# A change to a kernel

A Trainium2 kernel in raw Bass. Each change is traced through the code before it is run; then its result is given, and at the end why.

## The inputs

From the reference program:

~~~python
D_MODEL = 2048
BATCH = 1
SEQ = 256
DEPTH = 1
DEC_BATCH = 8
DEC_SEQ = 1
PAST_LEN = 2048
PAGE_SIZE = 128
HEAD_DIM = 64
ATT_W = D_MODEL // 4
RWKV_W = (3 * D_MODEL) // 8
CONV_W = D_MODEL - ATT_W - RWKV_W
ATT_HEADS = ATT_W // HEAD_DIM
RWKV_HEADS = RWKV_W // HEAD_DIM
W_LORA = 64
A_LORA = 64
G_LORA = 128
RWKV_PROJ = 3 * RWKV_W + W_LORA + A_LORA + G_LORA
MIX_PROJ = 3 * ATT_W + RWKV_PROJ + 3 * CONV_W
D_FF = ((8 * D_MODEL) // 3 + 255) // 256 * 256
CONV_K = 3
DILATION_GROUPS = ((128, 1), (512, 4), (2048, 16))
SWA_BUF = 2048
NORM_EPS = 1e-6
RWKV_GN_EPS = 64e-5
kernel_name = "hybrid_rwkv7_dilated_swa_shortconv_step"
~~~

The reference program's inputs, by name, type and shape:

~~~text
x_prompt: float32 [1, 256, 2048]
x_sample: float32 [8, 1, 2048]
cache_swa_k: float32 [1, 8, 2048, 8, 64]
cache_swa_v: float32 [1, 8, 2048, 8, 64]
state_wkv: float32 [1, 8, 12, 64, 64]
state_shift: float32 [1, 8, 2560]
state_conv: float32 [1, 8, 2, 768]
ffn1_norm: float32 [1, 2048]
ffn1_w_gate: float32 [1, 2048, 5632]
ffn1_w_up: float32 [1, 2048, 5632]
ffn1_w_down: float32 [1, 5632, 2048]
mix_norm: float32 [1, 2048]
w_in: float32 [1, 2048, 6400]
q_norm: float32 [1, 64]
k_norm: float32 [1, 64]
rwkv_mu: float32 [1, 2560]
rwkv_w0: float32 [1, 768]
rwkv_w2: float32 [1, 64, 768]
rwkv_a0: float32 [1, 768]
rwkv_a2: float32 [1, 64, 768]
rwkv_g2: float32 [1, 128, 768]
rwkv_k_k: float32 [1, 768]
rwkv_k_a: float32 [1, 768]
rwkv_r_k: float32 [1, 12, 64]
rwkv_ln_w: float32 [1, 768]
rwkv_ln_b: float32 [1, 768]
conv_w: float32 [1, 3, 768]
conv_b: float32 [1, 768]
w_out: float32 [1, 2048, 2048]
ffn2_norm: float32 [1, 2048]
ffn2_w_gate: float32 [1, 2048, 5632]
ffn2_w_up: float32 [1, 2048, 5632]
ffn2_w_down: float32 [1, 5632, 2048]
~~~

## The kernel

This version passes the check below. Parts that the changes do not touch are left out, as marked.

~~~python
from contextlib import ExitStack
import numpy as np
import concourse.bass as bass
from concourse import mybir
F32 = mybir.dt.float32
F32R = mybir.dt.float32r
U32 = mybir.dt.uint32
ACT = mybir.ActivationFunctionType
ALU = mybir.AluOpType
AX = mybir.AxisListType
P = 128
D = 2048
FF = 5632
MIX = 6400
T = 256
NB = 8
N = T + NB
KT = D // P
FT = FF // P
MT = MIX // P
CK = 4
CW = 2 * P
RING = 4
RW = 768
RT = RW // P
H = 12
C = 64
# ... lines 28 to 33 left out
GU_PER, DN_PER, IN_PER, OUT_PER = 8, 12, 4, 4
GU1 = 0
DN1 = GU1 + GU_PER * FT // 2
IN = DN1 + DN_PER * KT // 2
# ... lines 38 to 44 stand in the diff
VB = dict(w0=0, a0=6, kk=12, ka=18, rk=24, lnw=30, lnb=36, cw=42, cb=60, qn=66, kn=67)
def slope(h):
    return float(2.0 ** (-8.0 * (h + 1) / 8))
def tables():
# ... lines 49 to 52 left out
    mult = ((dist >= 0) & (dist <= SPAN)).astype(np.float32)
# ... lines 54 to 56 left out
    ident = np.eye(P, dtype=np.float32)
# ... lines 58 to 62 left out
    for s in (1, 2, 4, 8, 16, 32):
        up = (r // s % 2 == 0) & (c // s == r // s + 1)
        lo = (c // s % 2 == 0) & (r // s == c // s + 1)
# ... lines 66 to 82 left out
def build(nc, t, o):
# ... lines 84 to 86 left out
    def at(name, shape, dt, off):
        placed[name] = off
        return nc.alloc_sbuf_tensor_at(name, shape, dt, offset=base + off)
# ... lines 90 to 93 left out
    M0 = 66048
    hH = at("hH", [P, FT, N], F32R, M0)
    hL = at("hL", [P, FT, N], F32R, M0 + 46464)
    xH = at("xH", [P, KT, N], F32R, M0 + 92928)
    xL = at("xL", [P, KT, N], F32R, M0 + 109824)
    E0 = M0 + 126720
# ... lines 100 to 106 left out
    rs = at("rs", [P, N], F32, K0)
    sd = at("sd", [P, N], F32, K0 + 1056)
    vcol = at("vcol", [P, 2, 68], F32, K0 + 2112)
    cb = at("cb", [P, 2 * P], F32, K0 + 2656)
# ... lines 111 to 113 left out
    ident, blk = cb[:, 0:P], cb[:, P:2 * P]
# ... lines 115 to 119 left out
    yss = at("yss", [NB, 2, CW], F32, M0 + 92928 + 4096)
    yf = at("yf", [P, 2, 2, N], F32, M0 + 92928 + 6144)
    mixH = at("mixH", [P, KT, N], F32R, M0)
    mixL = at("mixL", [P, KT, N], F32R, M0 + 16896)
# ... lines 124 to 138 stand in the diff
    sc = at("sc", [P, 8, 384], F32, A0 + 11264)
# ... lines 140 to 147 stand in the diff
    pS = at("pS", [P, 3, 2, 32], F32, A0 + 37376)
    osm = at("osm", [P, 64], F32, A0 + 38144)
    sa = at("sa", [32, 2, 385], F32, E0 + 8448)
    calb = at("calb", [32, 768], F32, E0 + 11552)
    pex = at("pex", [32, 2, 64], F32, E0 + 5632)
    psf = at("psf", [P, 32], F32, E0 + 5504)
    shc = at("shc", [P, 180], F32, E0 + 4224)
    qkc = at("qkc", [P, 96], F32, E0 + 4960)
    shT = at("shT", [P, 20, NB], F32, E0)
# ... lines 157 to 160 left out
    cgat = at("cgat", [96, 50], F32, E0 + 3680)
    smal = at("smal", [96, 66], F32, E0 + 3936)
    G = RT * N * 4
# ... lines 164 to 169 left out
    L0 = F0 + G
    sw = at("sw", [P, RT, N], F32, L0)
    lc = at("lc", [P, RT, N], F32, L0 + G)
    aa = at("aa", [P, RT, N], F32, L0 + 2 * G)
    kk = at("kk", [P, RT, N], F32, L0 + 3 * G)
    t1 = at("t1", [P, RT, N], F32, L0 + 4 * G)
    t2 = at("t2", [P, RT, N], F32, L0 + 5 * G)
# ... lines 177 to 187 stand in the diff
    Qbd = at("Qbd", [P, H, P], F32, L0 + 12288)
    Zc = at("Zc", [P, H, C], F32, L0 + 18432)
    Xc = at("Xc", [P, H, C], F32, L0 + 21504)
    Qc = at("Qc", [P, H, C], F32, L0 + 24576)
# ... lines 192 to 199 left out
    ps = ctx.enter_context(nc.psum_tensor("ps", [P, 8, 512], F32))
    sems = {}
    def S(name):
        if name not in sems:
            sems[name] = ctx.enter_context(nc.semaphore(name))
        return sems[name]
# ... lines 206 to 210 left out
    views = {n: w_view(n) for n in ("ffn1_w_gate", "ffn1_w_up", "ffn1_w_down", "w_in", "w_out",
# ... lines 212 to 214 left out
    def load(sp, view, k0, nk, pair, first, per, i, k, fresh=False):
        if not fresh:
            sp.wait_ge(S("tail_made"), number(first, per, i, k) - RING + 1)
        sp.dma_start(raw[:, k % RING, 0:nk, :], view[:, k0:k0 + nk, bass.ds(pair * CW, CW)]
                     ).then_inc(S(f"landed{k % RING}"), 16)
    def head(act, nk, first, per, i, k, fresh=False):
        act.wait_ge(S(f"landed{k % RING}"), i * (16 * (per // RING)) + 16 * (first // RING + k // RING + 1))
        if not fresh:
            act.wait_ge(S("chunk_used"), number(first, per, i, k) - RING + 1)
        nc.scalar.activation(wH[:, k % RING, 0:nk, :], raw[:, k % RING, 0:nk, :], ACT.Copy
                             ).then_inc(S("head_made"), 1)
    def tail(dve, nk, first, per, i, k):
        dve.wait_ge(S("head_made"), number(first, per, i, k) + 1)
        nc.vector.tensor_tensor(wL[:, k % RING, 0:nk, :], raw[:, k % RING, 0:nk, :],
                                wH[:, k % RING, 0:nk, :].bitcast(F32), ALU.subtract
                                ).then_inc(S("tail_made"), 1)
    def products(pe, vH, vL, k0, nk, bank, start, stop, first, per, i, k):
        pe.wait_ge(S("tail_made"), number(first, per, i, k) + 1)
        for q in range(nk):
            for half in range(2):
                cols = slice(half * P, half * P + P)
                out = ps[:, bank + half, 0:N]
                a, b = start and q == 0, stop and q == nk - 1
                nc.tensor.matmul(out, wH[:, k % RING, q, cols], vH[:, k0 + q, :], start=a, stop=False)
                nc.tensor.matmul(out, wH[:, k % RING, q, cols], vL[:, k0 + q, :], start=False, stop=False)
                last = nc.tensor.matmul(out, wL[:, k % RING, q, cols], vH[:, k0 + q, :], start=False, stop=b)
        last.then_inc(S("chunk_used"), 1)
    def two(ap):
        return ap[:].unsqueeze(1).broadcast_to([P, 2, N])
# ... lines 244 to 263 left out
    def x_add(dve, w, q, bank, factor, used):
        dve.wait_ge(S("chunk_used"), used)
# ... lines 266 to 279 left out
    def norm_reciprocal(dve, w):
        dve.wait_ge(S("norm_root"), w + 1)
        nc.vector.reciprocal(rs[:], sd[:]).then_inc(S("norm_ready"), 1)
        dve.wait_ge(S("norm_ready"), w + 1)
    def gate_scale(dve, u, first, p):
        dve.wait_ge(S("chunk_used"), first + 4 + p * GU_PER)
        nc.vector.tensor_tensor(gt[:], ps[:, 0:2, 0:N], two(rs), ALU.mult).then_inc(S("gate_scaled"), 1)
# ... lines 287 to 289 left out
    def hidden(dve, u, first, p):
        dve.wait_ge(S("chunk_used"), first + GU_PER + p * GU_PER)
        nc.vector.tensor_tensor(ut[:], ps[:, 2:4, 0:N], two(rs), ALU.mult).then_inc(S("up_scaled"), 1)
# ... lines 293 to 295 left out
    def hidden_head(act, u, p):
        act.wait_ge(S("hidden_made"), FT // 2 * u + 1 + p)
        nc.scalar.activation(hH[:, bass.ds(p * 2, 2), :], hf[:], ACT.Copy).then_inc(S("hidden_head"), 1)
    def hidden_tail(dve, u, p):
        dve.wait_ge(S("hidden_head"), FT // 2 * u + 1 + p)
        nc.vector.tensor_tensor(hL[:, bass.ds(p * 2, 2), :], hf[:], hH[:, bass.ds(p * 2, 2), :].bitcast(F32),
                                ALU.subtract).then_inc(S("hidden_tail"), 1)
    FFN = ((0, GU1, DN1, "ffn1"), (1, GU2, DN2, "ffn2"))
    def sp_ffn(sp, u, gu, dn, name):
        def step(i, fresh=False):
            for k in range(GU_PER):
                load(sp, views[name + ("_w_gate" if k < 4 else "_w_up")], CK * (k % 4), CK, i, gu, GU_PER, i, k,
                     fresh=fresh and k < RING)
        step(0, fresh=u == 0)
        with sp.Fori(1, FT // 2) as i:
            step(i)
# ... lines 312 to 317 stand in the diff
                load(sp, views[name], CK * k, CK, i, first, 4, i, k)
# ... lines 319 to 348 left out
        for jj in range(2):
            down(0, jj, jj == 0)
        for jj in range(2 * u):
# ... lines 352 to 357 left out
    def stage_y(act, q, slot):
# ... lines 359 to 363 left out
        nc.scalar.activation(yss[:, slot, :], ps[0:NB, 2 * slot + 1, 0:CW], ACT.Copy).then_inc(S("y_staged"), 1)
    def act_in(act):
        for k in range(4):
            head(act, CK, IN, IN_PER, 0, k)
        squares_and_heads(act, 1, KT // 2 - 1, 1)
        for k in range(4):
            head(act, CK, IN + 4, IN_PER, 0, k)
# ... lines 371 to 379 stand in the diff
            9: [lambda: act_root(act, 1)],
# ... lines 381 to 383 left out
            18: [lambda: act_probs(act, 1)],
# ... lines 385 to 391 stand in the diff
                part()
# ... lines 393 to 439 left out
        for jj in range(2):
            down(0, jj, jj == 0)
        for jj in range(2 * u):
# ... lines 443 to 448 left out
    def y_add(dve, q, slot, used):
        dve.wait_ge(S("chunk_used"), used)
        if not early(q):
            dve.wait_ge(S("y_turned"), q - 1)
# ... lines 453 to 461 stand in the diff
            tail(dve, CK, IN, IN_PER, 0, k)
        x_add(dve, 1, KT // 2 - 1, 6, 0.5, IN)
        x_tails(dve, 1, KT // 2 - 1)
        for k in range(4):
            tail(dve, CK, IN + 4, IN_PER, 0, k)
        norm_reciprocal(dve, 1)
        project(dve, 0, 0)
# ... lines 469 to 479 stand in the diff
            9: [lambda: dve_norm(dve, 1), lambda: dve_sample_columns(dve)],
# ... lines 481 to 487 left out
            18: [lambda: dve_turned_probs(dve, 1), lambda: dve_key_scores(dve, (5,))],
# ... lines 489 to 497 stand in the diff
            for part in beside.get(i, []):
# ... lines 499 to 537 left out
        for jj in range(2):
            down(0, jj, jj == 0)
        for jj in range(2 * u):
# ... lines 541 to 556 left out
    def pe_in(pe):
# ... lines 558 to 561 left out
        for k in range(4):
            products(pe, xH, xL, CK * k, CK, 2, k == 0, k == 3, IN + 4, IN_PER, 0, k)
        for k in range(4):
# ... lines 565 to 577 stand in the diff
            10: [lambda: pe_sample_rows(pe)],
# ... lines 579 to 581 left out
            17: [lambda: pe_turn_probs(pe, 1)],
# ... lines 583 to 593 stand in the diff
            for part in beside.get(i, []):
# ... lines 595 to 601 left out
        for jj in range(2):
# ... lines 603 to 606 left out
    def pool_squares(pool, w):
        def add(q, slot):
            pool.wait_ge(S("squares_made"), 8 * w + 1 + q)
            pool.wait_ge(S("squares_added"), 8 * w + q)
            nc.gpsimd.tensor_tensor(acc[:], acc[:], sq[:, slot, :, :], ALU.add).then_inc(S("squares_added"), 1)
# ... lines 612 to 627 left out
        for jj in range(2):
# ... lines 629 to 631 left out
    def act_start(act):
        act.dma_start(cb[:], t["c_base"]).then_inc(S("base_in"), 16)
# ... lines 634 to 640 left out
    def sp_start(sp):
        xp = t["x_prompt"][0].rearrange("(b p) f -> p b f", p=P)
        sp.dma_start(xin[:], xp).then_inc(S("x_in"), 16)
# ... lines 644 to 658 left out
    def pe_start(pe):
        pe.wait_ge(S("base_in"), 16)
        pe.wait_ge(S("vectors_a_in"), 64)
        nc.tensor.transpose(ps[:, 0, 0:68], vrowa[:], ident[0:68, 0:68]).then_inc(S("vectors_a_turned"), 1)
# ... lines 663 to 682 left out
    pu, pb, pc = pj[:, 32:38], pj[:, 38:44], pj[:, 44:50]
    def vec(name, j=0, n=1):
        return vcol[:, 1, VB[name] + j:VB[name] + j + n]
    def spread(ap, n):
        return ap.unsqueeze(2).broadcast_to([P, ap.shape[1], n])
    chain = [0]
    def link(ins, dve):
        chain[0] += 1
        ins.then_inc(S("vector_step"), 1)
        dve.wait_ge(S("vector_step"), chain[0])
    def linked(instrs, dve):
        for ins in instrs:
# ... lines 695 to 773 stand in the diff
        pe.wait_ge(S("vectors_b_in"), 16 * 13)
        nc.tensor.transpose(ps[:, 4, 0:68], vrowb[:], ident[0:68, 0:68]).then_inc(S("vectors_b_turned"), 1)
# ... lines 776 to 792 left out
    def pe_sample_rows(pe):
        pe.wait_ge(S("kv_rows"), 1)
        pe.wait_ge(S("qkv_columns"), 1)
        nc.tensor.transpose(ps[0:96, 4, 0:P], qkc[:], ident).then_inc(S("qkv_turned"), 1)
# ... lines 797 to 927 left out
        mult = catt[:, 384:768][:, cols].unsqueeze(1).broadcast_to([P, 8, w])
# ... lines 929 to 937 left out
    def dve_key_scores(dve, seqs):
# ... lines 939 to 943 left out
        if seqs[-1] == NB - 1:
            dve.wait_ge(S("key_scores"), NB)
    def dve_sample_max(dve):
# ... lines 947 to 953 left out
        v.tensor_scalar(smal[0:32, 2:4], smal[0:32, 0:2], -1.0, None, ALU.mult).then_inc(S("sample_max"), 1)
    def dve_sample_probs(dve):
# ... lines 956 to 964 left out
        v.tensor_copy(pex[:], sa[:, :, 384:385].broadcast_to([32, 2, C])).then_inc(S("self_probs"), 1)
    def dve_turned_sample_probs(dve):
        dve.wait_ge(S("sample_turned"), 1)
        nc.vector.tensor_copy(pS[:].rearrange("p g a m -> p (g a m)"), ps[:, 7, 0:192]
                              ).then_inc(S("sample_columns"), 1)
    def dve_split_attention(dve):
        v = nc.vector
        dve.wait_ge(S("values_used"), NB)
# ... lines 973 to 984 left out
        v.tensor_tensor(mixL[:, 0:4, T:N], oo.rearrange("p (b j) -> p j b", b=NB),
                        mixH[:, 0:4, T:N].bitcast(F32), ALU.subtract).then_inc(S("sample_split"), 1)
    def pool_attention(pool):
        pool.dma_start(cgat[:], t["c_gather"]).then_inc(S("gather_in"), 16)
# ... lines 989 to 994 stand in the diff
        pool.dma_start(q_dram, qkr[0:32, :]).then_inc(S("queries_out"), 16)
        def rows(cache, b, dst, s):
            src = t[cache][0, b].rearrange("s h e -> s (h e)")
# ... lines 998 to 1038 left out
        pool.wait_ge(S("sample_split"), 1)
# ... lines 1040 to 1067 stand in the diff
        for m in range(18):
# ... lines 1069 to 1080 left out
        for n, src in ((1, t2), (2, t2)):
# ... lines 1082 to 1084 left out
            for j in range(RT):
                last = nc.tensor.matmul(ps[:, j, 0:N], blk, src[:, j, :], start=True, stop=True)
            last.then_inc(S("head_sums"), 1)
        pe.wait_ge(S("sample_vectors"), 6)
        for q in range(3):
# ... lines 1090 to 1099 stand in the diff
        nc.scalar.activation(pj[:, 31, :], pj[:, 31, :], ACT.Sigmoid).then_inc(S("lora_bent"), 1)
        act.wait_ge(S("mixed"), 20)
        for m in range(18):
            j = m % 6
            act.wait_ge(S("gates_made"), m + 1)
            src = ps[:, m % 8, 0:N]
            if m < 6:
                ins = nc.scalar.activation(sw[:, j, :], src, ACT.Sigmoid, bias=vec("w0", j))
            elif m < 12:
                ins = nc.scalar.activation(aa[:, j, :], src, ACT.Sigmoid, bias=vec("a0", j))
            else:
                ins = nc.scalar.activation(gg[:, j, :], src, ACT.Copy)
            ins.then_inc(S("gates_out"), 1)
# ... lines 1113 to 1121 left out
        ex(svec[:, 1, :].rearrange("p (b j) -> p j b", b=NB), sw[:, :, T:N], ACT.Exp, scale=-DECAY
           ).then_inc(S("sample_vectors"), 1)
# ... lines 1124 to 1135 stand in the diff
            v.tensor_tensor(dif[:, :, T:N], shT[:], px[:, :, T:N], ALU.subtract),
        ], dve)
        for j in [18, 19] + list(range(18)):
            v.scalar_tensor_tensor(px[:, j, :], dif[:, j, :], vcol[:, 0, VA["mu"] + j:VA["mu"] + j + 1],
                                   px[:, j, :], ALU.mult, ALU.add).then_inc(S("mixed"), 1)
# ... lines 1141 to 1143 left out
        for j in range(RT):
            v.tensor_scalar(t1[:, j, :], pkr[:, j, :], vec("kk", j), None, ALU.mult).then_inc(S("kk_raw"), 1)
# ... lines 1146 to 1150 left out
        v.tensor_tensor(aT[:, :, 0:T], lc[:, :, 0:T], sw[:, :, 0:T], ALU.subtract).then_inc(S("decay_logs"), 1)
# ... lines 1152 to 1157 left out
        instrs = [v.tensor_tensor(bT[:], kk[:], aa[:], ALU.mult)]
# ... lines 1159 to 1166 left out
        def smp(q):
            return svec[:, q, :].rearrange("p (b j) -> p j b", b=NB)
        v.tensor_scalar(smp(0), kk[:, :, T:N], -1.0, None, ALU.mult).then_inc(S("sample_vectors"), 1)
        for q, src in ((2, bT[:, :, T:N]), (3, pkr[:, :, T:N]), (4, pr[:, :, T:N]), (5, pvr[:, :, T:N])):
            v.tensor_copy(smp(q), src).then_inc(S("sample_vectors"), 1)
# ... lines 1172 to 1174 left out
        v.scalar_tensor_tensor(aT[:, :, 0:T], kk[:, :, 0:T], -1.0, aT[:, :, 0:T], ALU.mult, ALU.mult
                               ).then_inc(S("decayed"), 1)
        v.tensor_tensor(bT[:, :, 0:T], bT[:, :, 0:T], t1[:, :, 0:T], ALU.mult).then_inc(S("decayed"), 1)
# ... lines 1178 to 1206 stand in the diff
        a = cm[:, m:m + 1, :].unsqueeze(1)
        return (a.bitcast(U32) if bits else a).broadcast_to([P, 2, RT, C])
# ... lines 1209 to 1216 left out
    def feat(h):
# ... lines 1218 to 1224 stand in the diff
                pe.wait_ge(S("chunk_y"), 3)
                pe.wait_ge(S("chunk_state"), 2)
            for x, src in enumerate((pvr, bT, pkr)):
# ... lines 1228 to 1230 left out
            pe.wait_ge(S("tokens_staged"), 3 * blk2 + 3)
# ... lines 1232 to 1243 left out
            pe.wait_ge(S("grams_out"), 6 * blk2 + 1)
            grams(0, pkr, pr)
            pe.wait_ge(S("grams_out"), 6 * blk2 + 6)
            pe.wait_ge(S("x_blocks"), 10 * blk2 + 2)
            for n, lv in enumerate(LEVELS):
# ... lines 1249 to 1251 left out
                pe.wait_ge(S("level_q_out"), 5 * blk2 + n + 1)
# ... lines 1253 to 1255 left out
                if n < 4:
                    pe.wait_ge(S("level_qbd_out"), 2 * (4 * blk2 + n + 1))
# ... lines 1258 to 1260 left out
                    pe.wait_ge(S("x_blocks"), 2 * (5 * blk2 + n + 2))
                pe.wait_ge(S("z_level"), 5 * blk2 + n + 1)
# ... lines 1263 to 1268 left out
            for cp in range(2):
# ... lines 1270 to 1272 left out
                if n:
                    pe.wait_ge(S("chunk_state"), n)
                    pe.wait_ge(S("chunk_av_out"), 2 * blk2 + 2)
# ... lines 1276 to 1281 left out
                    pe.wait_ge(S("chunk_av_out"), 1)
# ... lines 1283 to 1288 stand in the diff
                        last = nc.tensor.matmul(ps[feat(h), 6, h // 2 * C:h // 2 * C + C], ST[feat(h), h // 2, :],
# ... lines 1290 to 1302 left out
                    last = nc.tensor.matmul(out, tok[R, 0, d], Ark[R, pos(h), :], start=False, stop=True)
# ... lines 1304 to 1309 stand in the diff
        for j in range(RT):
            last = nc.tensor.matmul(ps[:, j, 0:N], blk, pvr[:, j, :], start=True, stop=True)
# ... lines 1312 to 1317 left out
    def act_chunks(act):
        cp = nc.scalar.activation
        for blk2 in range(2):
            act.wait_ge(S("tokens_turned"), blk2 + 1)
# ... lines 1322 to 1324 left out
            act.wait_ge(S("x_level"), 5 * blk2 + 1)
            for a in range(2):
                r = slice(a * C, a * C + C)
                cp(Xbd[r, :, r], Xc[r, :, :], ACT.Copy).then_inc(S("x_blocks"), 1)
            for n in range(4):
                act.wait_ge(S("level_q_out"), 5 * blk2 + n + 1)
                for a in range(2):
                    r = slice(a * C, a * C + C)
                    cp(Qbd[r, :, r], Qc[r, :, :], ACT.Copy).then_inc(S("level_qbd_out"), 1)
                act.wait_ge(S("x_level"), 5 * blk2 + n + 2)
# ... lines 1335 to 1340 stand in the diff
        cp(bT[:], pvr, ACT.Square).then_inc(S("group_squares"), 1)
# ... lines 1342 to 1344 left out
        cp(mixH[:, 4:10, :], pvr, ACT.Copy).then_inc(S("rwkv_head"), 1)
    def dve_chunks(dve):
        v = nc.vector
        dve.wait_ge(S("masks_in"), 16)
        for blk2 in range(2):
            g = 5 * blk2
            i64 = cm[:, 0, :].unsqueeze(1).broadcast_to([P, H, C])
            if blk2 == 0:
                dve.wait_ge(S("blocks_cleared"), 3)
# ... lines 1354 to 1358 left out
            for a in range(2):
                r = slice(a * C, a * C + C)
                v.tensor_tensor(split(Abd[r, :, r]), region(1)[r], mask(SL)[r], ALU.mult).then_inc(S("grams_out"), 1)
# ... lines 1362 to 1364 left out
            for n in range(5):
# ... lines 1366 to 1368 left out
                v.copy_predicated(split(Zc[:]), mask(6 + 2 * n, True), region(1)).then_inc(S("z_level"), 1)
# ... lines 1370 to 1375 stand in the diff
                v.tensor_copy(split(Fc[R]), region(r)[R]).then_inc(S("chunk_av_out"), 1)
            for cp in range(2):
                n = 2 * blk2 + cp
                R = slice(cp * C, cp * C + C)
                if n:
                    dve.wait_ge(S("chunk_as"), n)
                    dve.wait_ge(S("chunk_av_out"), 2 * blk2 + 2)
                    v.tensor_tensor(split(Fc[R]), region(0)[R], split(Fc[R]), ALU.add).then_inc(S("chunk_f_out"), 1)
# ... lines 1384 to 1397 left out
                if n:
                    dve.wait_ge(S("chunk_y"), 2 * n)
# ... lines 1400 to 1405 stand in the diff
        dve.wait_ge(S("group_root"), 1)
        link(v.reciprocal(bT[:], bT[:]), dve)
        link(v.tensor_tensor(pvr, pvr, bT[:], ALU.mult), dve)
# ... lines 1409 to 1411 left out
        v.tensor_tensor(pvr, pvr, gg[:], ALU.mult).then_inc(S("rwkv_made"), 1)
# ... lines 1413 to 1426 left out
    @block.sync
# ... lines 1428 to 1434 stand in the diff
    def _(act):
# ... lines 1436 to 1445 stand in the diff
    @block.vector
    def _(dve):
# ... lines 1448 to 1458 stand in the diff
    @block.tensor
    def _(pe):
# ... lines 1461 to 1467 stand in the diff
    @block.gpsimd
    def _(pool):
        pool_start(pool)
# ... lines 1471 to 1477 stand in the diff
        pool_last(pool)
    ctx.close()
_INS = ['x_prompt', 'x_sample', 'cache_swa_k', 'cache_swa_v', 'state_wkv', 'state_shift', 'state_conv',
# ... lines 1481 to 1508 left out
~~~

## The check

Each version is built for the chip and then run in the instruction-level simulator with its race detector on. The run must end, and the outputs must be finite and agree with the reference within bounds. A version can fail by a data race, a semaphore race, a deadlock, NaN or inf, wrong values, a read of memory that it has not written, or a refusal by the build. The simulator fills memory that was never written with NaN and refuses most reads of bytes that still belong to an earlier tile.

## Change 1, to the kernel above

~~~diff
--- before.py
+++ after.py
@@ -38,7 +38,6 @@
 OUT = IN + IN_PER * MT // 2
 GU2 = OUT + OUT_PER * KT // 2
 DN2 = GU2 + GU_PER * FT // 2
-BESIDE = 7
 DN_KT = [4] * 8 + [3] * 4
 DN_K0 = [sum(DN_KT[:k]) for k in range(DN_PER)]
 VA = dict(ffn1=0, mix=16, ffn2=32, mu=48)
@@ -124,15 +123,12 @@
     A0 = M0
     PB = M0 + 40128
     pj = at("pj", [P, MT, N], F32, PB)
-    Q0 = M0 + 92928
-    crow = at("crow", [16, RW], F32, Q0)
-    srow = at("srow", [NB, 20 * P], F32, Q0 + 3072)
-    zc = at("zc", [P, RT, T + 2], F32, Q0 + 13312)
-    yc = at("yc", [P, RT, N], F32, Q0 + 19520)
-    zs = at("zs", [P, RT, 3, NB], F32, Q0 + 25856)
-    zo = at("zo", [P, 10, RT], F32, Q0 + 26432)
+    crow = at("crow", [96, P], F32, E0 + 1664)
+    srow = at("srow", [80, 2, P], F32, E0 + 640)
+    zs = at("zs", [P, RT, 3, NB], F32, A0 + 38400)
+    zo = at("zo", [P, 10, RT], F32, A0 + 38976)
     zoT = at("zoT", [60, P], F32, E0 + 6144)
-    ctmp = at("ctmp", [P, RT, NB], F32, Q0 + 27168)
+    ctmp = at("ctmp", [P, RT, NB], F32, A0 + 39232)
     so = at("so", [P, 2, P], F32, E0 + 6656)
     kv = at("kv", [P, 4, 512], F32, A0)
     catt = at("catt", [P, 768], F32, A0 + 8192)
@@ -140,8 +136,8 @@
     rq = at("rq", [P, 8, N], F32, A0 + 23552)
     qkr = at("qkr", [96, P], F32, A0 + 32000)
     kb = [at("kb0", [P, 3, 512], F32, A0 + 23552),
-          at("kb1", [P, 3, 512], F32, PB + 52800 - 12288),
-          at("kb2", [P, 3, 512], F32, PB + 52800 - 6144)]
+          at("kb1", [P, 3, 512], F32, PB + 32 * N * 4 - 12288),
+          at("kb2", [P, 3, 512], F32, PB + 32 * N * 4 - 6144)]
     vb = at("vb", [P, 2, 3, 512], F32, A0 + 11264)
     qb = at("qb", [P, 2, 512], F32, A0 + 32512)
     ss = at("ss", [P, 3, 2, NB, 4], F32, A0 + 36608)
@@ -177,11 +173,11 @@
     lora = at("lora", [P, 2, RW], F32, M0 + 4224)
     dif = at("dif", [P, 20, N], F32, L0)
     rst = at("rst", [P, T], F32, E0 + 12544)
-    S1 = at("S1", [96, C, C], F32, L0)
-    S2 = at("S2", [96, C, C], F32, L0 + 16384)
-    sT = at("sT", [96, 3, P], F32, L0 + 32768)
-    sv = at("sv", [96, 6, C], F32, L0 + 34304)
-    ycat = at("ycat", [96, 2, C], F32, L0 + 35840)
+    S1 = at("S1", [96, C, C], F32, 16384)
+    S2 = at("S2", [96, C, C], F32, 32768)
+    sT = at("sT", [96, 3, P], F32, M0 + 4224)
+    sv = at("sv", [96, 6, C], F32, M0 + 5760)
+    ycat = at("ycat", [96, 2, C], F32, M0 + 7296)
     cm = at("cm", [P, 16, C], F32, E0 + 8448)
     Abd = at("Abd", [P, H, P], F32, L0)
     Xbd = at("Xbd", [P, H, P], F32, L0 + 6144)
@@ -312,6 +308,11 @@
         with sp.Fori(0, KT // 2) as i:
             for k in range(DN_PER):
                 load(sp, views[name + "_w_down"], DN_K0[k], DN_KT[k], i, dn, DN_PER, i, k)
+    def sp_in(sp):
+        for lo, hi, shift in ((0, 6, 0), (6, 15, 10), (15, 25, -9)):
+            with sp.Fori(lo, hi) as i:
+                for k in range(4):
+                    load(sp, views["w_in"], CK * k, CK, i + shift, IN, IN_PER, i, k)
     def sp_square(sp, name, pairs, first):
         with sp.Fori(0, pairs) as i:
             for k in range(4):
@@ -371,9 +372,6 @@
         norm_root(act, 1)
         for k in range(4):
             head(act, CK, IN + 8, IN_PER, 0, k)
-        with act.Fori(3, BESIDE) as i:
-            for k in range(4):
-                head(act, CK, IN, IN_PER, i, k)
         beside = {
             7: [lambda: act_squares(act)],
             8: [lambda: act_root(act, 0)],
@@ -385,7 +383,7 @@
             19: [lambda: act_attended(act)],
             21: [lambda: act_sample_exp(act)],
         }
-        for i in range(BESIDE, MT // 2):
+        for i in range(3, MT // 2):
             for k in range(4):
                 head(act, CK, IN, IN_PER, i, k)
             for part in beside.get(i, []):
@@ -453,9 +451,12 @@
         nc.vector.scalar_tensor_tensor(yf[:, slot, :, :], ps[:, 4 + 2 * slot:6 + 2 * slot, 0:N], 0.5,
                                        xr[:, bass.ds(q * 2, 2), :], ALU.mult, ALU.add
                                        ).then_inc(S("x_ready"), 1)
+    def column_pair(q):
+        return q if q < 6 else q + 10 if q < 15 else q - 9
     def project(dve, q, bank):
         dve.wait_ge(S("chunk_used"), IN + IN_PER + q * IN_PER)
-        nc.vector.tensor_tensor(pj[:, bass.ds(q * 2, 2), :], ps[:, bank:bank + 2, 0:N], two(rs), ALU.mult
+        c = 2 * column_pair(q)
+        nc.vector.tensor_tensor(pj[:, c:c + 2, :], ps[:, bank:bank + 2, 0:N], two(rs), ALU.mult
                                 ).then_inc(S("projected"), 1)
     def dve_in(dve):
         for k in range(4):
@@ -469,11 +470,6 @@
         for k in range(4):
             tail(dve, CK, IN + 8, IN_PER, 0, k)
         project(dve, 1, 2)
-        with dve.Fori(0, (BESIDE - 3) // 2) as i:
-            for jj in range(2):
-                for k in range(4):
-                    tail(dve, CK, IN + 12 + 4 * jj, 8, i, k)
-                project(dve, i * 2 + (2 + jj), 2 * jj)
         beside = {
             7: [lambda: dve_vectors(dve)],
             8: [lambda: dve_norm(dve, 0)],
@@ -489,9 +485,11 @@
             19: [lambda: dve_key_scores(dve, (6, 7))],
             20: [lambda: dve_sample_max(dve)],
             21: [lambda: dve_sample_probs(dve)],
-            22: [lambda: dve_turned_sample_probs(dve)],
+            22: [lambda: dve_turned_sample_probs(dve), lambda: dve_conv_rows(dve), lambda: dve_conv_in(dve)],
+            23: [lambda: dve_conv_taps(dve)],
+            24: [lambda: dve_conv_samples(dve)],
         }
-        for i in range(BESIDE, MT // 2):
+        for i in range(3, MT // 2):
             for k in range(4):
                 tail(dve, CK, IN, IN_PER, i, k)
             project(dve, i - 1, 2 * ((i - 1) % 2))
@@ -565,13 +563,8 @@
             if k == 0:
                 pe.wait_ge(S("projected"), 1)
             products(pe, xH, xL, CK * k, CK, 0, k == 0, k == 3, IN + 8, IN_PER, 0, k)
-        with pe.Fori(0, (BESIDE - 3) // 2) as i:
-            for jj in range(2):
-                pe.wait_ge(S("projected"), 2 + jj + i * 2)
-                for k in range(4):
-                    products(pe, xH, xL, CK * k, CK, 2 - 2 * jj, k == 0, k == 3, IN + 12 + 4 * jj, 8, i, k)
-        pe_vectors(pe)
         beside = {
+            6: [lambda: pe_vectors(pe)],
             7: [lambda: pe_head_sums(pe, 0)],
             8: [lambda: pe_head_sums(pe, 1)],
             9: [lambda: pe_token_major(pe)],
@@ -583,11 +576,12 @@
             18: [lambda: pe_values(pe)],
             19: [lambda: pe_turn_key_scores(pe)],
             21: [lambda: pe_turn_sample_probs(pe)],
+            20: [lambda: pe_turn_state_rows(pe)],
             22: [lambda: pe_sample_values(pe, (0, 1))],
             23: [lambda: pe_sample_values(pe, (2, 3, 4))],
             24: [lambda: pe_sample_values(pe, (5, 6, 7))],
         }
-        for i in range(BESIDE, MT // 2):
+        for i in range(3, MT // 2):
             pe.wait_ge(S("projected"), i - 1)
             for k in range(4):
                 products(pe, xH, xL, CK * k, CK, 2 * (i % 2), k == 0, k == 3, IN, IN_PER, i, k)
@@ -695,79 +689,83 @@
             chain[0] += 1
             ins.then_inc(S("vector_step"), 1)
         dve.wait_ge(S("vector_step"), chain[0])
-    def pool_shift_conv(pool):
-        pool.wait_ge(S("projected"), MT // 2)
-        pool.dma_start(crow[:], t["state_conv"][0].rearrange("b i f -> (b i) f")).then_inc(S("rows_in"), 16)
-        pool.dma_start(srow[:], t["state_shift"][0]).then_inc(S("rows_in"), 16)
-        pool.dma_start(o[11][0, :, 0, :], t["state_conv"][0][:, 1, :]).then_inc(S("written"), 16)
-        pool.wait_ge(S("state_rows"), 3)
+    def pool_state_rows(pool):
+        pool.wait_ge(S("conv_rows"), 1)
+        pool.dma_start(o[6][0, 0].rearrange("i (r c) -> (i r) c", c=P), zoT[0:12, :]).then_inc(S("written"), 16)
+        for b in range(NB):
+            pool.dma_start(o[11][0, b, 1, :].rearrange("(r c) -> r c", c=P), zoT[12 + 6 * b:18 + 6 * b, :]
+                           ).then_inc(S("written"), 16)
+        pool.wait_ge(S("state_rows"), 2)
         pool.dma_start(o[5][0].rearrange("a (r c) -> (a r) c", c=P), so[0:20, 0, :]).then_inc(S("written"), 16)
         shift = o[10][0].rearrange("b (r c) -> (b r) c", c=P)
         pool.dma_start(shift[0:100, :], so[20:120, 0, :]).then_inc(S("written"), 16)
         pool.dma_start(shift[100:160, :], so[0:60, 1, :]).then_inc(S("written"), 16)
-        pool.dma_start(o[6][0, 0].rearrange("i (r c) -> (i r) c", c=P), zoT[0:12, :]).then_inc(S("written"), 16)
-        for b in range(NB):
-            pool.dma_start(o[11][0, b, 1, :].rearrange("(r c) -> r c", c=P), zoT[12 + 6 * b:18 + 6 * b, :]
-                           ).then_inc(S("written"), 16)
-    def pe_shift_conv(pe):
+    def pe_turn_state_rows(pe):
         pe.wait_ge(S("rows_in"), 32)
-        for j in range(RT):
-            nc.tensor.transpose(ps[:, 0, j * 16:j * 16 + 16], crow[:, j * P:j * P + P], ident[0:16, 0:16])
-        for j in range(20):
-            last = nc.tensor.transpose(ps[:, 1, j * NB:j * NB + NB], srow[:, j * P:j * P + P], ident[0:NB, 0:NB])
+        nc.tensor.transpose(ps[:, 7, 192:288], crow[:], ident[0:96, 0:96])
+        for h in range(2):
+            last = nc.tensor.transpose(ps[:, 7, 288 + 80 * h:368 + 80 * h], srow[:, h, :], ident[0:80, 0:80])
         last.then_inc(S("rows_turned"), 1)
-        pe.wait_ge(S("shift_columns"), 1)
-        nc.tensor.transpose(ps[0:120, 4, 0:P], shc[:, 0:120], ident)
-        nc.tensor.transpose(ps[0:60, 5, 0:P], shc[:, 120:180], ident).then_inc(S("shift_turned"), 1)
+    def pe_shift(pe):
         pe.wait_ge(S("conv_state"), 2)
+        pe.wait_ge(S("projected"), MT // 2 - 1)
         nc.tensor.transpose(ps[0:60, 3, 0:P], zo[:].rearrange("p c r -> p (c r)"), ident
                             ).then_inc(S("conv_turned"), 1)
-    def act_shift_conv(act):
+        pe.wait_ge(S("shift_columns"), 1)
+        nc.tensor.transpose(ps[0:120, 6, 0:P], shc[:, 0:120], ident)
+        nc.tensor.transpose(ps[0:60, 7, 0:P], shc[:, 120:180], ident).then_inc(S("shift_turned"), 1)
+    def act_shift(act):
+        act.wait_ge(S("conv_made"), 1)
+        nc.scalar.activation(mixH[:, 10:16, :], pu, ACT.Copy).then_inc(S("conv_head"), 1)
+        act.wait_ge(S("conv_turned"), 1)
+        nc.scalar.activation(zoT[:], ps[0:60, 3, 0:P], ACT.Copy).then_inc(S("conv_rows"), 1)
         act.wait_ge(S("shift_turned"), 1)
-        nc.scalar.activation(so[0:120, 0, :], ps[0:120, 4, 0:P], ACT.Copy).then_inc(S("state_rows"), 1)
-        nc.scalar.activation(so[0:60, 1, :], ps[0:60, 5, 0:P], ACT.Copy).then_inc(S("state_rows"), 1)
-        act.wait_ge(S("conv_turned"), 1)
-        nc.scalar.activation(zoT[:], ps[0:60, 3, 0:P], ACT.Copy).then_inc(S("state_rows"), 1)
-        act.wait_ge(S("conv_made"), 1)
-        nc.scalar.activation(mixH[:, 10:16, :], yc[:], ACT.Copy).then_inc(S("conv_head"), 1)
-    def dve_shift_conv(dve):
-        dve.wait_ge(S("projected"), MT // 2)
-        v = nc.vector
-        v.tensor_copy(shc[:].rearrange("p (c r) -> p r c", r=20), pj[:, 12:32, T - 1:N]
-                      ).then_inc(S("shift_columns"), 1)
-        linked([
-            v.memset(zc[:, :, 0:2], 0.0),
-            v.tensor_tensor(zc[:, :, 2:T + 2], pc[:, :, 0:T], pu[:, :, 0:T], ALU.mult),
-            v.tensor_tensor(zs[:, :, 2, :], pc[:, :, T:N], pu[:, :, T:N], ALU.mult),
-        ], dve)
-        v.tensor_copy(zo[:, 0:2, :].rearrange("p c r -> p r c"), zc[:, :, T:T + 2]).then_inc(S("conv_state"), 1)
-        v.tensor_copy(zo[:, 2:10, :].rearrange("p c r -> p r c"), zs[:, :, 2, :]).then_inc(S("conv_state"), 1)
+        nc.scalar.activation(so[0:120, 0, :], ps[0:120, 6, 0:P], ACT.Copy).then_inc(S("state_rows"), 1)
+        nc.scalar.activation(so[0:60, 1, :], ps[0:60, 7, 0:P], ACT.Copy).then_inc(S("state_rows"), 1)
+    def dve_conv_rows(dve):
         dve.wait_ge(S("rows_turned"), 1)
         linked([
-            v.tensor_copy(shT[:].rearrange("p r b -> p (r b)"), ps[:, 1, 0:160]),
-            v.tensor_copy(zs[:, :, 0:2, :].rearrange("p r i b -> p r b i"),
-                          ps[:, 0, 0:96].rearrange("p (r b i) -> p r b i", b=NB, i=2)),
+            nc.vector.tensor_copy(shT[:].rearrange("p r b -> p b r"),
+                                  ps[:, 7, 288:448].rearrange("p (b r) -> p b r", r=20)),
+            nc.vector.tensor_copy(zs[:, :, 0:2, :].rearrange("p r i b -> p b i r"),
+                                  ps[:, 7, 192:288].rearrange("p (b i r) -> p b i r", b=NB, i=2)),
         ], dve)
-        for i in range(3):
+    def dve_conv_in(dve):
+        v = nc.vector
+        dve.wait_ge(S("projected"), 15)
+        link(v.tensor_tensor(pc, pc, pu, ALU.mult), dve)
+        v.tensor_copy(zo[:, 0:2, :].rearrange("p c r -> p r c"), pc[:, :, T - 2:T]).then_inc(S("conv_state"), 1)
+        v.tensor_copy(zo[:, 2:10, :].rearrange("p c r -> p r c"), pc[:, :, T:N]).then_inc(S("conv_state"), 1)
+    def dve_conv_taps(dve):
+        for i in (2, 1, 0):
+            back = 2 - i
             for j in range(RT):
-                out, src = yc[:, j, 0:T], zc[:, j, i:i + T]
-                if i == 0:
-                    ins = v.tensor_scalar(out, src, vec("cw", j), vec("cb", j), ALU.mult, ALU.add)
+                out, src = pu[:, j, back:T], pc[:, j, 0:T - back]
+                if i == 2:
+                    ins = nc.vector.tensor_scalar(out, src, vec("cw", 12 + j), vec("cb", j), ALU.mult, ALU.add)
                 else:
-                    ins = v.scalar_tensor_tensor(out, src, vec("cw", 6 * i + j), out, ALU.mult, ALU.add)
+                    ins = nc.vector.scalar_tensor_tensor(out, src, vec("cw", 6 * i + j), out, ALU.mult, ALU.add)
                 chain[0] += 1
                 ins.then_inc(S("vector_step"), 1)
             dve.wait_ge(S("vector_step"), chain[0])
-        smp = yc[:, :, T:N]
+    def dve_conv_samples(dve):
+        v = nc.vector
+        smp = pu[:, :, T:N]
         linked([v.tensor_tensor(smp, zs[:, :, 0, :], spread(vec("cw", 0, 6), NB), ALU.mult),
                 v.tensor_tensor(ctmp[:], zs[:, :, 1, :], spread(vec("cw", 6, 6), NB), ALU.mult)], dve)
         link(v.tensor_tensor(smp, smp, ctmp[:], ALU.add), dve)
-        link(v.tensor_tensor(ctmp[:], zs[:, :, 2, :], spread(vec("cw", 12, 6), NB), ALU.mult), dve)
+        link(v.tensor_tensor(ctmp[:], pc[:, :, T:N], spread(vec("cw", 12, 6), NB), ALU.mult), dve)
         link(v.tensor_tensor(smp, smp, ctmp[:], ALU.add), dve)
         link(v.tensor_tensor(smp, smp, spread(vec("cb", 0, 6), NB), ALU.add), dve)
-        v.tensor_tensor(yc[:], yc[:], pb, ALU.mult).then_inc(S("conv_made"), 1)
+        v.tensor_tensor(pu, pu, pb, ALU.mult).then_inc(S("conv_made"), 1)
+    def dve_shift(dve):
+        v = nc.vector
+        dve.wait_ge(S("projected"), MT // 2)
+        v.tensor_copy(shc[:].rearrange("p (c r) -> p r c", r=20), pj[:, 12:32, T - 1:N]
+                      ).then_inc(S("shift_columns"), 1)
         dve.wait_ge(S("conv_head"), 1)
-        v.tensor_tensor(mixL[:, 10:16, :], yc[:], mixH[:, 10:16, :].bitcast(F32), ALU.subtract
+        dve.wait_ge(S("conv_made"), 1)
+        v.tensor_tensor(mixL[:, 10:16, :], pu, mixH[:, 10:16, :].bitcast(F32), ALU.subtract
                         ).then_inc(S("conv_split"), 1)
     pq, pk, pv = pj[:, 0:4], pj[:, 4:8], pj[:, 8:12]
     def pe_vectors(pe):
@@ -989,6 +987,11 @@
         pool.wait_ge(S("projected"), 1)
         pool.wait_ge(S("squares_added"), 16)
         pool.dma_start(catt[:], t["c_att"]).then_inc(S("att_tables_in"), 16)
+        pool.dma_start(crow[:], t["state_conv"][0].rearrange("b i (r c) -> (b i r) c", c=P)).then_inc(S("rows_in"), 16)
+        pool.dma_start(srow[:], t["state_shift"][0].rearrange("b (r c) -> (b r) c", c=P
+                                                              ).rearrange("(h q) c -> q h c", h=2)
+                       ).then_inc(S("rows_in"), 16)
+        pool.dma_start(o[11][0, :, 0, :], t["state_conv"][0][:, 1, :]).then_inc(S("written"), 16)
         pool.wait_ge(S("norm_summed"), 2)
         pool.dma_start(calb[:], t["c_alibi"]).then_inc(S("alibi_in"), 16)
         pool.wait_ge(S("sample_rows"), 1)
@@ -1040,28 +1043,59 @@
         pool.dma_start(lora[0:C, 0, :], t["rwkv_w2"][0]).then_inc(S("lora_in"), 16)
         pool.dma_start(lora[C:P, 0, :], t["rwkv_a2"][0]).then_inc(S("lora_in"), 16)
         pool.dma_start(lora[:, 1, :], t["rwkv_g2"][0]).then_inc(S("lora_in"), 16)
+        pool.wait_ge(S("chunk_used"), OUT)
+        pool.dma_start(S1[:], t["state_wkv"][0].rearrange("b h v k -> (b h) v k")).then_inc(S("state_in"), 16)
         pool.dma_start(cm[:], t["c_masks"].rearrange("p (m c) -> p m c", c=C)).then_inc(S("masks_in"), 16)
     pr, pkr, pvr = pj[:, 12:18], pj[:, 18:24], pj[:, 24:30]
     px = pj[:, 12:32]
     pf = ps[:].rearrange("p b c -> p (b c)")
     def pool_rwkv(pool):
-        pool.wait_ge(S("decayed"), 4)
-        pool.dma_start(S1[:], t["state_wkv"][0].rearrange("b h v k -> (b h) v k")).then_inc(S("state_in"), 16)
         pool.wait_ge(S("vectors_staged"), 1)
         pool.dma_start(s_dram.rearrange("(t p) c -> p t c", p=96), sT[:]).then_inc(S("vectors_out"), 16)
         pool.wait_ge(S("vectors_out"), 16)
         pool.dma_start(sv[:], s_dram.rearrange("(q m) (a e) -> (m a) q e", q=6, a=2)).then_inc(S("vectors_back"), 16)
+        for m in (Abd, Xbd, Qbd):
+            if m is Abd:
+                pool.wait_ge(S("decayed"), 4)
+            nc.gpsimd.memset(m[:], 0.0).then_inc(S("blocks_cleared"), 1)
+        pool.wait_ge(S("vectors_back"), 16)
+        pool.wait_ge(S("state_in"), 16)
+        pool.wait_ge(S("gather_in"), 16)
+        def key(q):
+            return sv[:, q, :].unsqueeze(1).broadcast_to([96, C, C])
+        def val(ap):
+            return ap.unsqueeze(2).broadcast_to([96, C, C])
+        g, steps = nc.gpsimd, [0]
+        def step(ins):
+            steps[0] += 1
+            ins.then_inc(S("pool_step"), 1)
+            pool.wait_ge(S("pool_step"), steps[0])
+        def key_sum(out):
+            w = C // 2
+            while w > 1:
+                step(g.tensor_tensor(S2[:, :, 0:w], S2[:, :, 0:w], S2[:, :, w:2 * w], ALU.add))
+                w //= 2
+            step(g.tensor_tensor(out, S2[:, :, 0], S2[:, :, 1], ALU.add))
+        step(g.tensor_tensor(S2[:], S1[:], key(0), ALU.mult))
+        key_sum(smal[:, 0:C])
+        step(g.tensor_tensor(S1[:], S1[:], key(1), ALU.mult))
+        step(g.tensor_tensor(S2[:], val(smal[:, 0:C]), key(2), ALU.mult))
+        step(g.tensor_tensor(S1[:], S1[:], S2[:], ALU.add))
+        step(g.tensor_tensor(S2[:], val(sv[:, 5, :]), key(3), ALU.mult))
+        g.tensor_tensor(S1[:], S1[:], S2[:], ALU.add).then_inc(S("sample_state"), 1)
         pool.wait_ge(S("sample_state"), 1)
         pool.dma_start(o[9][0].rearrange("b h v k -> (b h) v k"), S1[:]).then_inc(S("sample_state_out"), 16)
+        step(g.tensor_tensor(S2[:], S1[:], key(4), ALU.mult))
+        key_sum(smal[:, 0:C])
+        for a in range(2):
+            g.tensor_scalar(ycat[:, a, :], smal[:, 0:C], cgat[:, 48 + a:49 + a], None, ALU.mult
+                            ).then_inc(S("sample_y"), 1)
         pool.wait_ge(S("sample_state_out"), 16)
-        pool.wait_ge(S("sample_turned_y"), 1)
-        for m in (Abd, Xbd, Qbd):
-            nc.gpsimd.memset(m[:], 0.0).then_inc(S("blocks_cleared"), 1)
         pool.wait_ge(S("final_state"), 1)
         for a in range(2):
             pool.dma_start(o[4][0, 0].rearrange("(j a) v k -> a v j k", a=2)[a], wkT[:, :, a * C:a * C + C]
                            ).then_inc(S("written"), 16)
-        pool.wait_ge(S("written"), 16 * (5 + NB + 2))
+        pool.wait_ge(S("written"), 16 * (4 + NB + 2))
     def pe_gates(pe):
         pe.wait_ge(S("lora_in"), 48)
         pe.wait_ge(S("lora_bent"), 2)
@@ -1090,10 +1124,6 @@
             last = nc.tensor.transpose(ps[0:96, 6, q * P:q * P + P],
                                        svec[:, 2 * q:2 * q + 2, :].rearrange("p a m -> p (a m)"), ident)
         last.then_inc(S("vectors_turned"), 1)
-        pe.wait_ge(S("sample_y"), 2)
-        pe.wait_ge(S("gather_in"), 16)
-        nc.tensor.matmul(ps[:, 7, 0:48], ycat[:].rearrange("p a e -> p (a e)"), cgat[:, 0:48],
-                         start=True, stop=True).then_inc(S("sample_turned_y"), 1)
     def act_gates(act):
         act.wait_ge(S("mixed"), 2)
         nc.scalar.activation(pj[0:C, 30, :], pj[0:C, 30, :], ACT.Tanh).then_inc(S("lora_bent"), 1)
@@ -1124,12 +1154,13 @@
         act.wait_ge(S("decays"), 2)
         ex(lc[:, :, 0:T], lc[:, :, 0:T], ACT.Exp, scale=-DECAY).then_inc(S("decays"), 1)
         act.wait_ge(S("vectors_turned"), 1)
-        act.wait_ge(S("decayed"), 4)
         nc.scalar.activation(sT[:].rearrange("p q c -> p (q c)"), ps[0:96, 6, 0:384], ACT.Copy
                              ).then_inc(S("vectors_staged"), 1)
     def dve_gates(dve):
         v = nc.vector
         dve.wait_ge(S("conv_split"), 1)
+        dve.wait_ge(S("shift_columns"), 1)
+        dve.wait_ge(S("conv_turned"), 1)
         linked([
             v.tensor_tensor(dif[:, :, 1:T], px[:, :, 0:T - 1], px[:, :, 1:T], ALU.subtract),
             v.tensor_scalar(dif[:, :, 0:1], px[:, :, 0:1], -1.0, None, ALU.mult),
@@ -1178,29 +1209,6 @@
         v.tensor_tensor(pkr[:, :, 0:T], pkr[:, :, 0:T], t1[:, :, 0:T], ALU.mult).then_inc(S("decayed"), 1)
         link(v.tensor_copy(wc[:], lc[:, :, C - 1:T:C]), dve)
         v.tensor_tensor(pr[:, :, 0:T], pr[:, :, 0:T], lc[:, :, 0:T], ALU.mult).then_inc(S("decayed"), 1)
-        dve.wait_ge(S("state_in"), 16)
-        dve.wait_ge(S("vectors_back"), 16)
-        dve.wait_ge(S("gather_in"), 16)
-        def key(q):
-            return sv[:, q, :].unsqueeze(1).broadcast_to([96, C, C])
-        def val(ap):
-            return ap.unsqueeze(2).broadcast_to([96, C, C])
-        link(v.tensor_tensor(S2[:], S1[:], key(0), ALU.mult), dve)
-        linked([v.tensor_reduce(smal[:, 0:C], S2[:], AX.X, ALU.add),
-                v.tensor_tensor(S1[:], S1[:], key(1), ALU.mult)], dve)
-        link(v.tensor_tensor(S2[:], val(smal[:, 0:C]), key(2), ALU.mult), dve)
-        link(v.tensor_tensor(S1[:], S1[:], S2[:], ALU.add), dve)
-        link(v.tensor_tensor(S2[:], val(sv[:, 5, :]), key(3), ALU.mult), dve)
-        v.tensor_tensor(S1[:], S1[:], S2[:], ALU.add).then_inc(S("sample_state"), 1)
-        dve.wait_ge(S("sample_state"), 1)
-        link(v.tensor_tensor(S2[:], S1[:], key(4), ALU.mult), dve)
-        link(v.tensor_reduce(smal[:, 0:C], S2[:], AX.X, ALU.add), dve)
-        for a in range(2):
-            v.tensor_scalar(ycat[:, a, :], smal[:, 0:C], cgat[:, 48 + a:49 + a], None, ALU.mult
-                            ).then_inc(S("sample_y"), 1)
-        dve.wait_ge(S("sample_turned_y"), 1)
-        v.tensor_copy(pvr[:, :, T:N].rearrange("p j b -> p b j"),
-                      ps[:, 7, 0:48].rearrange("p (b j) -> p b j", b=NB)).then_inc(S("sample_y_placed"), 1)
     SU, IU, SL = 1, 2, 3
     LEVELS = (2, 4, 8, 16, 32)
     def mask(m, bits=False):
@@ -1218,7 +1226,7 @@
         return slice(h % 2 * C, h % 2 * C + C)
     def pe_chunks(pe):
         pe.wait_ge(S("decayed"), 4)
-        pe.wait_ge(S("sample_y_placed"), 1)
+        pe.wait_ge(S("vectors_staged"), 1)
         for blk2 in range(2):
             cols = slice(blk2 * P, blk2 * P + P)
             if blk2:
@@ -1283,6 +1291,11 @@
                 for h in range(H):
                     last = nc.tensor.matmul(spot(1, h)[R, :], Zc[R, pos(h), :], Fc[R, pos(h), :], start=True, stop=True)
                 last.then_inc(S("chunk_u"), 1)
+                if n == 3:
+                    pe.wait_ge(S("sample_y"), 2)
+                    pe.wait_ge(S("gather_in"), 16)
+                    nc.tensor.matmul(ps[:, 7, 0:48], ycat[:].rearrange("p a e -> p (a e)"), cgat[:, 0:48],
+                                     start=True, stop=True).then_inc(S("sample_turned_y"), 1)
                 if n:
                     pe.wait_ge(S("chunk_y"), 2 * n - 1)
                     for h in range(H):
@@ -1304,6 +1317,7 @@
                 last.then_inc(S("chunk_o"), 1)
         pe.wait_ge(S("chunk_state"), 4)
         pe.wait_ge(S("chunk_y"), 7)
+        pe.wait_ge(S("sample_y_placed"), 1)
         for j in range(RT):
             last = nc.tensor.transpose(pf[0:C, 3072 + j * P:3072 + j * P + P], ST[:, j, :], ident)
         last.then_inc(S("state_turned"), 1)
@@ -1335,6 +1349,10 @@
                 for a in range(2):
                     r = slice(a * C, a * C + C)
                     cp(Xbd[r, :, r], Xc[r, :, :], ACT.Copy).then_inc(S("x_blocks"), 1)
+        act.wait_ge(S("sample_state_out"), 16)
+        act.wait_ge(S("sample_y"), 2)
+        for k in range(4):
+            head(act, CK, OUT, OUT_PER, 0, k)
         act.wait_ge(S("state_turned"), 1)
         cp(wkT[:].rearrange("p j c -> p (j c)"), pf[0:C, 3072:3072 + RW], ACT.Copy).then_inc(S("final_state"), 1)
         act.wait_ge(S("group_centred"), 1)
@@ -1370,6 +1388,10 @@
                 if n < 4:
                     dve.wait_ge(S("level_x"), 4 * blk2 + n + 1)
                     v.copy_predicated(split(Xc[:]), mask(7 + 2 * n, True), region(2)).then_inc(S("x_level"), 1)
+            if blk2:
+                dve.wait_ge(S("sample_y"), 2)
+                for k in range(4):
+                    tail(dve, CK, OUT, OUT_PER, 0, k)
             dve.wait_ge(S("chunk_av"), blk2 + 1)
             for cp, r in ((0, 0), (1, 3)):
                 R = slice(cp * C, cp * C + C)
@@ -1400,6 +1422,9 @@
                     v.tensor_tensor(y, ps[:, 6, 0:384].rearrange("p (j c) -> p j c", c=C), y, ALU.add
                                     ).then_inc(S("chunk_y"), 1)
                 dve.wait_ge(S("chunk_state"), n + 1)
+        dve.wait_ge(S("sample_turned_y"), 1)
+        v.tensor_copy(pvr[:, :, T:N].rearrange("p j b -> p b j"),
+                      ps[:, 7, 0:48].rearrange("p (b j) -> p b j", b=NB)).then_inc(S("sample_y_placed"), 1)
         dve.wait_ge(S("chunk_y"), 7)
         dve.wait_ge(S("group_sums"), 1)
         v.scalar_tensor_tensor(pvr, ps[:, 0:RT, 0:N], -1.0 / C, pvr, ALU.mult, ALU.add).then_inc(S("group_centred"), 1)
@@ -1428,7 +1453,7 @@
     def _(sp):
         sp_start(sp)
         sp_ffn(sp, *FFN[0])
-        sp_square(sp, "w_in", MT // 2, IN)
+        sp_in(sp)
         sp_square(sp, "w_out", KT // 2, OUT)
         sp_ffn(sp, *FFN[1])
     @block.scalar
@@ -1436,10 +1461,8 @@
         act_start(act)
         act_ffn(act, *FFN[0][:3])
         act_in(act)
-        for k in range(4):
-            head(act, CK, OUT, OUT_PER, 0, k)
         act_split_attention(act)
-        act_shift_conv(act)
+        act_shift(act)
         act_rwkv(act)
         act_out(act)
         act_ffn(act, *FFN[1][:3])
@@ -1448,11 +1471,9 @@
         dve_start(dve)
         dve_ffn(dve, *FFN[0][:3])
         dve_in(dve)
-        for k in range(4):
-            tail(dve, CK, OUT, OUT_PER, 0, k)
         project(dve, MT // 2 - 1, 0)
         dve_split_attention(dve)
-        dve_shift_conv(dve)
+        dve_shift(dve)
         dve_rwkv(dve)
         dve_out(dve)
         dve_ffn(dve, *FFN[1][:3])
@@ -1461,7 +1482,7 @@
         pe_start(pe)
         pe_ffn(pe, *FFN[0][:3])
         pe_in(pe)
-        pe_shift_conv(pe)
+        pe_shift(pe)
         pe_rwkv(pe)
         pe_out(pe)
         pe_ffn(pe, *FFN[1][:3])
@@ -1471,7 +1492,7 @@
         pool_squares(pool, 0)
         pool_squares(pool, 1)
         pool_attention(pool)
-        pool_shift_conv(pool)
+        pool_state_rows(pool)
         pool_rwkv(pool)
         pool_squares(pool, 2)
         pool_y(pool)
~~~

### Trace

1. The diff, in order.
   - `BESIDE` is removed. `crow`, `srow`, `zs`, `zo`, `ctmp` move; `zc`, `yc` go. `kb1`, `kb2` move to end at `PB + 32*N*4`.
   - `S1`, `S2` move to offsets 16384 and 32768. `sT`, `sv`, `ycat` move to M0+4224, 5760, 7296.
   - `sp_in` and `column_pair` permute the projection pairs. The `Fori` loops of ACT, DVE and PE become Python loops from 3.
   - `pe_vectors` goes to `beside[6]`, state-row transposes (bank 7) to 20, convolution parts to 22, 23, 24.
   - `pool_shift_conv` becomes `pool_state_rows`; its first three DMAs move into `pool_attention`. `pe_shift` uses banks 3, 6, 7.
   - The `S1` load moves behind `chunk_used >= OUT`. The sample recurrence moves from DVE to Pool (`pool_step`).
   - The final wait on `written` goes from `16 * (5 + NB + 2)` to `16 * (4 + NB + 2)`.
   - The `ycat` matmul goes into PE's n == 3 chunk; the first heads and tails of `OUT` go later.

2. Is the permutation consistent? `sp_in` uses shifts 0, +10, -9 on [0,6), [6,15), [15,25). `column_pair` gives q, q+10, q-9 on the same ranges. q=6 goes to pair 16 (tiles 32, 33), q=14 to pair 24, q=15 to pair 6, q=24 to pair 15. Each pair is hit once, and the ring number still uses `i`. This closes.

3. Do the unrolled loops keep banks and counts? At i=3 PE waits `projected >= 2` and writes bank 2, whose last user q=1 is the second increment. DVE then does `project(2, 0)`, the bank PE used for i=2. At i=24 PE uses bank 0, and the later `project(dve, MT // 2 - 1, 0)` reads it. Closes.

4. Do `kb1`, `kb2` survive? They cover PB+21504 to PB+33792. Tiles 18 and 19 (q=18, at i=19) end at 20*1056 = 21120. Tile 20 is written at i=20 (q=19), after `dve_key_scores(dve, (6, 7))` at i=19, which ends with `dve.wait_ge(S("key_scores"), NB)`. Closes.

5. Small buffers. `osm` ends at A0+38400; `zs` takes 576 bytes to 38976; `zo` 240 to 39216; `ctmp` 39232 to 39424, below PB = A0+40128. `shT` is E0 to E0+640, `srow` to 1664, `crow` to 2176, with printed neighbours `cgat` at 3680. The loads follow `squares_added >= 16`. The placement of the FFN temporaries is left out. No printed overlap among these small buffers.

6. State rows. `crow` is 96 rows (b i r), transposed to columns 192:288 of bank 7. `srow[:, h, :]` is 80 rows, giving 288:368 and 368:448. DVE reads them as (b r), r=20 and (b i r), matching. `pe_turn_state_rows` waits only for `rows_in` 32. Could another engine be reading bank 7 then? The bank of `dve_sample_max` and of `act_attended` is in left-out lines, so this stays undecided. DVE's printed reads of bank 7 come at i=22, after `sample_turned` from PE's later i=21 part; closed for those.

7. Convolution values. `pc` becomes the product after `projected >= 15` (q=14 is pair 24). The old `pu` is dead afterwards. For i=2 the output is `pu[0:T]` from `pc[0:T]` with tap 12 and bias; i=1 adds `pc[0:T-1]` to `pu[1:T]`; i=0 adds shift 2. Each round waits on `chain[0]`. Samples use `zs` 0, 1 and `pc[T:N]` with taps 0, 6, 12. `zo` takes `pc[T-2:T]` and `pc[T:N]`. Right.

8. `pe_shift` writes bank 3 after `projected >= 24`; q=23 was the last reader of banks 2, 3. Banks 6, 7 follow `shift_columns`, which DVE issues after its split attention. ACT drains them before `lora_bent`, which `pe_gates` awaits. Closes.

9. `S1` at 16384 and `S2` at 32768 hold 16384 bytes each, ending at 49152; the ring has the size of 4 chunks of 4*256*4 = 16384 bytes per buffer, so they fit two ring buffers. `chunk_used >= OUT` says the last w_in product is complete, hence its head and tail too. The next heads wait `sample_state_out >= 16` and `sample_y >= 2`; the tails wait `sample_y >= 2`. Every read of S1 and S2 precedes those. The load cannot meet a live weight.

10. Pool arithmetic. `key_sum` halves 64 to 2, w = 32, 16, 8, 4, 2, then sums columns 0 and 1. Each instruction is followed by a wait on `pool_step`, so the warning about Q7 cores running ahead is met. All operands are SBUF, legal for Pool. `sv` overlaps `lora`, but `vectors_turned` comes from PE after the gate matmuls, and MATMULs complete in order. `Abd`, `Xbd`, `Qbd` are cleared after `decayed >= 4`.

11. Deadlock? Pool needs `decayed` and `vectors_staged`, neither behind a chunk. DVE waits for `sample_y` in block 2, ACT for `sample_state_out` after its loop, PE at n == 3. Pool waits for `final_state` only after both `sample_y`. No cycle. The `ycat` matmul uses bank 7; whether state products use that bank is in left-out lines. The final transposes reach column 3840, bank 7, only after `sample_y_placed`.

12. Now `written`. Before: `o[11]` row 0 (1), `o[5]` (1), shift (2), `o[6]` (1), NB rows, and 2 for `wkT`: 5 + 8 + 2 = 15, and the wait was 16*15 = 240. After: `o[11]` row 0 in `pool_attention` (1), `o[6]` (1), NB = 8, `o[5]` (1), shift (2), `wkT` (2): again 15 DMAs, 240 increments. The wait is 16*(4+8+2) = 224.

13. Can that shortfall be harmless? No printed line waits on `written` in between, so both `wkT` stores may be in flight. Moving the `o[11]` copy earlier does not take its 16 off the semaphore. The Trainium skill's page on DMA bandwidth and descriptors says completion is not FIFO per issuing engine and that an intermediate value does not tell which bytes have landed. So 224 can be met with either `wkT` store unfinished, or by partial increments of both. The wait no longer establishes that the second `wkT` store has read its source or landed. That is a wait which different increments can meet. A later full wait in `pool_last` would not repair this one.

14. Weighing. The layout, permutation, convolution, Pool recurrence and deferral of the weights close on printed lines; bank 7 at i=20 and at n == 3 rests on left-out ones. The wait of 224 against 240 DMA increments is present on every schedule, and a semaphore race report is forecast there. A data race on a source buffer reused later would be only its consequence.

Verdict before the run: it fails with a semaphore race (chance of passing: 27 in 100).

### Result

The version failed with a semaphore race.

~~~text
SemaphoreRace: Pool (I-12256) waits for semaphore $243 written >= 224, which can be met by Pool (I-12253) (incremented it to 224) and also by Pool (I-12254) (incremented it to 240): on hardware the wait may pass after either.
~~~

## Trying a fix

Steps 12 and 13 found it: the wait for `written` at 224 asks for fourteen of fifteen DMAs, so I-12253 (to 224) and I-12254 (to 240) can both meet it. The repair has to count all fifteen, at the line that set it off: `16 * (5 + NB + 2)`.

~~~diff
--- before.py
+++ after.py
@@ -1096,5 +1096,5 @@
             pool.dma_start(o[4][0, 0].rearrange("(j a) v k -> a v j k", a=2)[a], wkT[:, :, a * C:a * C + C]
                            ).then_inc(S("written"), 16)
-        pool.wait_ge(S("written"), 16 * (4 + NB + 2))
+        pool.wait_ge(S("written"), 16 * (5 + NB + 2))
     def pe_gates(pe):
         pe.wait_ge(S("lora_in"), 48)
~~~

With 240 the wait needs every increment issued so far, and the message itself gives 240 as the total after I-12254, so it can neither pass early nor starve. Moving the `o[11]` copy leaves the total unchanged, so later counts on `written` likely still hold. The remaining risk is a fault that this stop hid, such as an overlap or a bank 7 access in a left-out line, or wrong values in the moved recurrence. That weighs less than the closed count. Chance of passing: 82 in 100.

The patched version passed the check.

The run confirms that the full count removes the race and does not starve the wait; the patched version was not run on a chip. The patch cures the fault: the wait now requires all fifteen completions, as it did before the change. It gives up only the chance to pass with a store outstanding, and the moved DMAs and the Pool recurrence stay. The printed lines show no other place to mend.

## Why change 1 failed

A wait meant to cover a set of DMAs has to count every increment on the semaphore that can arrive before or among those of the set. By the checker's rule, an increment that the wait did not count is safe when it is ordered after the wait or after the increments that the wait counted. Before the change `5 + NB + 2` left none uncounted. On a chip the wait could pass with one `wkT` store unfinished or both partly landed. Whether that spoils data is unclear, since the placement of `wkT` and the body of `pool_last` are left out.

The trace in hindsight. Steps 12 and 13 decided it. Step 10 says "Each instruction is followed by a wait on `pool_step`", which is false: the last add into `S1` increments `sample_state` and the wait is on that, and the two `ycat` scalings and the three memsets have no `pool_step` wait. Step 9's "The load cannot meet a live weight" rests on the ring's placement, which is left out, and step 5 leaves the FFN temporaries open. Step 6 and the bank 7 doubt of step 11 were left open; the patched version keeps both places unchanged, and the simulator reported no fault there. That settles nothing about the chip.

To carry over. When a change moves DMAs between functions but leaves them on the same semaphore, recount every increment up to the later wait: the total follows the semaphore, not the function that issues the DMA.
